# A change to a kernel

A Trainium2 kernel in raw Bass. Each change is traced through the code before it is run; then its result is given, and at the end why.

## The inputs

From the reference program:

~~~python
D_MODEL = 1024
BATCH = 1
SEQ = 1024
DEPTH = 1
DEC_BATCH = 1
DEC_SEQ = 1024
PAST_LEN = 128
D_MIX = D_MODEL
HEAD_DIM = 64
N_Q_HEADS = 8
N_KV_HEADS = 2
D_ATT = N_Q_HEADS * HEAD_DIM
D_KV = N_KV_HEADS * HEAD_DIM
D_LRU = D_MIX - D_ATT
N_LRU_BLOCKS = 8
LRU_BLOCK = D_LRU // N_LRU_BLOCKS
CONV_W = 4
CONV_PAD_LEFT = 2
LRU_C = 8.0
D_IN = D_ATT + 2 * D_KV + 2 * D_LRU
SPLITS = (D_ATT, D_ATT + D_KV, D_ATT + 2 * D_KV, D_ATT + 2 * D_KV + D_LRU)
GRID_W = 64
ROPE_THETA = 10000.0
ROPE_FREQS = HEAD_DIM // 4
Q_BLOCK = 128
N_EXPERTS = 64
TOP_K = 6
N_GROUPS = 8
TOPK_GROUPS = 4
D_EXPERT = 256
D_SHARED = 256
ROUTED_SCALE = 2.5
MOE_BLOCK = 128
N_MOD = 6
EPS = 1e-6
DN_ALPHA = (2.0 * DEPTH) ** 0.25
DN_BETA = (8.0 * DEPTH) ** -0.25
kernel_name = 'hybrid_rglru_gqa_moe_encoder'
~~~

The reference program's inputs, by name, type and shape:

~~~text
x_prompt: float32 [1, 1024, 1024]
x_sample: float32 [1, 1024, 1024]
c_prompt: float32 [1, 1024]
c_sample: float32 [1, 1024]
w_ada: float32 [1, 1024, 6144]
b_ada: float32 [1, 6144]
w_in: float32 [1, 1024, 1792]
q_norm_g: float32 [1, 64]
k_norm_g: float32 [1, 64]
conv_w: float32 [1, 4, 512]
conv_b: float32 [1, 512]
lru_wa: float32 [1, 2, 8, 64, 64]
lru_ba: float32 [1, 2, 512]
lru_wx: float32 [1, 2, 8, 64, 64]
lru_bx: float32 [1, 2, 512]
lru_lambda: float32 [1, 2, 512]
attn_out_g: float32 [1, 512]
lru_out_g: float32 [1, 512]
w_out: float32 [1, 1024, 1024]
ln1_g: float32 [1, 1024]
ln1_b: float32 [1, 1024]
w_router: float32 [1, 1024, 64]
router_bias: float32 [1, 64]
w_exp_in: float32 [1, 64, 1024, 512]
w_exp_out: float32 [1, 64, 256, 1024]
w_sh_in: float32 [1, 1024, 512]
w_sh_out: float32 [1, 256, 1024]
ln2_g: float32 [1, 1024]
ln2_b: float32 [1, 1024]
~~~

## The kernel

This version passes the check below. Parts that the changes do not touch are left out, as marked.

~~~python
from contextlib import ExitStack
import numpy as np
import concourse.bass as bass
from concourse import mybir
F32 = mybir.dt.float32
I32 = mybir.dt.int32
U32 = mybir.dt.uint32
ALU = mybir.AluOpType
ACT = mybir.ActivationFunctionType
AX = mybir.AxisListType
P = 128
D = 1024
KD = D // P
NB = 2
SEQ = 1024
T = NB * SEQ
NT = T // P
HD = 64
NQ = 8
NKV = 2
# ... lines 21 to 24 left out
KL = D_LRU // P
# ... lines 26 to 28 left out
EPS = 1e-6
# ... lines 30 to 32 left out
N_EXP = 64
# ... lines 34 to 36 left out
D_E = 256
ROUTED_SCALE = 2.5
GRID_W = 64
RING = 4
# ... lines 41 to 45 left out
    def __init__(self, eng, sem, trip=0, per=0, base=0):
        self.eng, self.sem, self.trip, self.per, self.base, self.n = eng, sem, trip, per, base, 0
# ... lines 48 to 53 left out
def front(nc, a, keep, hr, qx, cst, mod_d, lru_d, list_d, acc_d, u2_d, apart):
# ... lines 55 to 62 left out
    with ExitStack() as ctx:
        sb = lambda n, s, d=F32: ctx.enter_context(nc.sbuf_tensor("fr_" + n, s, d))
        ps = lambda n, s: ctx.enter_context(nc.psum_tensor("fr_" + n, s, F32))
        sem = lambda n: used.append(nc.alloc_semaphore("fr_" + n)) or used[-1]
        wq = sb("wq", [P, KD, D_QKV])
        wf = sb("wf", [P, 4, KD, P])
        uT = sb("uT", [P, KD, SEQ])
# ... lines 70 to 89 left out
        st = sb("stats", [P, 2, 2, 6])
# ... lines 91 to 160 left out
        def _(sp):
# ... lines 162 to 169 left out
            def features(n):
# ... lines 171 to 175 left out
                sp.dma_start(wf[:, n % 4, :, :], a["w_in"][:, col:col + P].rearrange("(k p) f -> p k f", p=P)).then_inc(wf_in[n % 4], 16)
# ... lines 177 to 180 left out
            def second(n):
# ... lines 182 to 184 left out
                sp.dma_start(w2[:, n % 6, :], a["w_ada"][k * P:(k + 1) * P, W2 + q * D:W2 + (q + 1) * D]).then_inc(w2_in[n % 6], 16)
# ... lines 186 to 196 left out
            for s in range(NB * SLOTS):
# ... lines 198 to 208 left out
                if s == 12:
                    sp.wait_ge(p2_mm, 32)
                    sp.dma_start(wq[:], a["w_in"][:, 0:D_QKV].rearrange("(k p) f -> p k f", p=P)).then_inc(wq_in, 16)
                    sp.dma_start(gain[:], a["qk_gain"].partition_broadcast(P)).then_inc(tab_in, 16)
                    sp.wait_ge(mod2_ready, 16)
                    for j in range(4):
                        sp.dma_start(mod_d[:, W2:].rearrange("b (q j f) -> j b q f", q=4, j=4)[j], mod2[32 * j:32 * j + NB, :, :]).then_inc(mod2_out, 16)
# ... lines 216 to 224 left out
        def _(pool):
# ... lines 226 to 246 left out
            nc.gpsimd.iota(fill[:, :, 0:1], [[0, 4], [1, P], [0, 1]], base=T, channel_multiplier=0).then_inc(fills, 1)
# ... lines 248 to 277 left out
        def _(act):
            def turn(g, k):
                u = turn_use[g, k]
                b, h = divmod(g, 2)
                act.wait_ge(pt_mm, u + 1)
                if g >= 2:
                    act.wait_ge(kv_mm, 4 * (h + 1))
                nc.scalar.activation(uT[:, k, h * 512:(h + 1) * 512], pT[:, u % 2, :], ACT.Identity, bias=modc[:, k, b:b + 1],
                                     scale=modc[:, KD + k, b:b + 1]).then_inc(pt_copied, 1)
            def feature(s):
# ... lines 288 to 290 left out
                if branch == 0:
                    if n:
                        act.wait_ge(xc_ready, n)
                    dst = xl[:, 2 + h * 512:2 + (h + 1) * 512]
                else:
                    if n >= 2:
                        act.wait_ge(lru_out[n % 2], 16 * (n // 2))
                    dst = gl[:, n % 2, h * 512:(h + 1) * 512]
                nc.scalar.activation(dst, pF[:, u % 2, :], ACT.Copy).then_inc(feat_copied, 1)
# ... lines 300 to 356 left out
            nc.scalar.activation(sc[:], c_[:], ACT.Silu).then_inc(silu_done, 1)
            nc.scalar.activation(sc32[:, :, 0:NB], c_[:], ACT.Silu).then_inc(silu_done, 1)
# ... lines 359 to 389 left out
        def _(dve):
# ... lines 391 to 410 left out
            def stats(n):
                x = x_of(n)
                dve.wait_ge(x_in[n % 8], 16 * (n // 8 + 1))
                for c in range(2):
                    i = nc.vector.bn_stats(st[:, n % 2, c, :], x[:, c * 512:(c + 1) * 512])
                step(i)
                passed(dve, apart)
                step(nc.vector.bn_aggr(mv[:, n % 4, :], st[:, n % 2, :, :].rearrange("p a s -> p (a s)")))
                nc.vector.tensor_scalar(ve[:, n % 4:n % 4 + 1], mv[:, n % 4, 1:2], EPS, None, ALU.add).then_inc(var_ready, 1)
# ... lines 420 to 423 left out
            def modulation():
# ... lines 425 to 428 left out
                for j in range(4):
                    m = slice(4 * j, 4 * j + 4)
                    nc.vector.scalar_tensor_tensor(modc[:, m, :], acc[:, j, :, 0:NB], float(j // 2),
                                                   bcol[:, m].unsqueeze(2).to_broadcast([P, 4, NB]), ALU.add, ALU.add).then_inc(modc_ready, 1)
# ... lines 433 to 537 left out
        def _(pe):
            def turn(g, k):
                u = turn_use[g, k]
                if k == 0:
                    pe.wait_ge(xn_ready, 4 * (g + 1))
                if u >= 2:
                    pe.wait_ge(pt_copied, u - 1)
                for j in range(4):
                    t = nc.tensor.transpose(pT[:, u % 2, j * P:(j + 1) * P], x_of(4 * g + j)[:, k * P:(k + 1) * P], ident)
                t.then_inc(pt_mm, 1)
                if k == KD - 1:
                    pe.wait_ge(pt_mm, u + 1)
                    pe.sem_inc(x_done, 1)
# ... lines 551 to 646 left out
def attention(nc, hr, mod_d, lru_d, w_out, chan_gain, qx, keep, lruT, shared, apart):
    qT, kT, v = keep
    wo, cg, cst, grow, mrow, rms = shared
    GQ = NQ // NKV
    KT = SEQ // P
# ... lines 652 to 654 left out
    with ExitStack() as ctx:
        sb = lambda n, s, d=F32: ctx.enter_context(nc.sbuf_tensor(n, s, d))
        ps = lambda n, s: ctx.enter_context(nc.psum_tensor(n, s, F32))
        sem = lambda n: used.append(nc.alloc_semaphore("at_" + n)) or used[-1]
# ... lines 659 to 675 left out
        pB = ps("at_pB", [P, 512])
        SS = 2 * P
        wo_in, gain_in, wo_folded, mods_in, once = (sem("wo_in"), sem("gain_in"), sem("wo_folded"), sem("mods_in"),
# ... lines 679 to 706 left out
        def _(sp):
# ... lines 708 to 710 left out
            for b in range(NB):
                sp.dma_start(lruT[:, :, b * SEQ:(b + 1) * SEQ], lru_d[:, b * SEQ:(b + 1) * SEQ].rearrange("(c p) t -> p c t", p=P)).then_inc(lru_in[b], 16)
# ... lines 713 to 730 left out
        def _(act):
# ... lines 732 to 737 left out
            def copy_0(n):
# ... lines 739 to 743 left out
                nc.scalar.activation(pT[:, m % 2, 0:KT // 2, at, :], pX[:, 0, :].rearrange("p (k q) -> p k q", q=P), ACT.Copy).then_inc(t0_copied, 1)
            exps(0)
            for n in range(END):
# ... lines 747 to 751 left out
                if m is not None:
# ... lines 753 to 755 left out
                    nc.scalar.activation(RR[:], pB[:, 0:2 * P].rearrange("p (i q) -> p i q", q=P), ACT.Copy).then_inc(rr_copied, 1)
                t = recurrence_tile(n, 0)
                if t is not None:
                    if t % KT == 0:
                        act.wait_ge(lru_in[t // KT], 16)
                    if t:
                        act.wait_ge(lsum_ready, t)
                    nc.scalar.activation(lsq[:], lruT[:, :, t * P:(t + 1) * P], ACT.Square).then_inc(lsq_ready, 1)
# ... lines 764 to 770 left out
        def _(dve):
# ... lines 772 to 776 left out
            def copy_1(n):
# ... lines 778 to 782 left out
                nc.vector.tensor_copy(pT[:, m % 2, KT // 2:KT, at, :], pX[:, 1, :].rearrange("p (k q) -> p k q", q=P)).then_inc(t1_copied, 1)
            def row_sums(m):
                dve.wait_ge(exp_ready, GQ * m + GQ)
# ... lines 786 to 789 left out
                nc.vector.tensor_copy(rrb[:], rr[:, at:at + GQ].rearrange("p (i g) -> p i g", g=NKV).unsqueeze(3).to_broadcast([P, 2, NKV, HD])).then_inc(rrb_ready, 1)
# ... lines 791 to 795 left out
            def fold(c):
                w, i = 1 - c // GQ, c % GQ
                if c == 0:
                    dve.wait_ge(gain_in, 16)
                    dve.wait_ge(wo_in, 16)
                    dve.wait_ge(mods_in, 16 * (1 + 2 * NB))
                nc.vector.scalar_tensor_tensor(wo[:, w, i, :], wo[:, w, i, :], cg[:, w, i:i + 1], grow[:], ALU.mult, ALU.mult).then_inc(wo_folded, 1)
            maxs(0)
            for n in range(END):
# ... lines 805 to 830 left out
                if t is not None and t < NB:
                    nc.vector.tensor_scalar(mrow[:, t, 1, :], mrow[:, t, 1, :], 1.0, None, ALU.add).then_inc(wo_folded, 1)
            dve.wait_ge(ssa_mm, NT)
            dve.wait_ge(ssl_mm, NT)
            nc.vector.tensor_scalar(var[:], pB[:, SS:SS + 2 * NT], ALPHA ** 2 / D_LRU, ALPHA ** 2 * EPS, ALU.mult, ALU.add).then_inc(var_ready, 1)
            dve.wait_ge(wo_folded, 2 * GQ + NB)
        @block.tensor
        def _(pe):
            ident, ones = cst[:, 0, :], cst[:, 2, :]
            def scores(n):
                t = n // NQ
                if n % NQ == 0 and t >= 2:
                    pe.wait_ge(q_in[t % 2], t // 2 * 32)
                if n >= 2:
                    pe.wait_ge(exp_ready, n - 1)
                i, g, b = n % NQ // 2, n % 2, t // KT
                for h in range(2):
                    rows = slice(h * HD, (h + 1) * HD)
                    q = qT[rows, i, t * P:(t + 1) * P] if h == g else qx[rows, t % 2, i, :]
                    m = nc.tensor.matmul(pS[:, n % 2, h * 512:(h + 1) * 512], q, kT[rows, b, g, :], start=True, stop=True)
                m.then_inc(s_mm, 1)
            def transposes(n):
                pe.wait_ge(exp_ready, n + 1)
                for h, (done, copied) in enumerate(((t0_mm, t0_copied), (t1_mm, t1_copied))):
# ... lines 855 to 858 left out
                    m.then_inc(done, 1)
            def values(m, part):
                if part == 0:
                    pe.wait_ge(t0_copied, GQ * (m + 1))
                    pe.wait_ge(t1_copied, GQ * (m + 1))
# ... lines 864 to 873 left out
            def row_sums(m):
# ... lines 875 to 877 left out
                for i in range(2):
                    r = nc.tensor.transpose(pB[:, i * P:(i + 1) * P], rrb[:, i, :, :].rearrange("p g d -> p (g d)"), ident)
                r.then_inc(rr_mm, 1)
            def square_sum(col, src, ready, t, done, copies):
# ... lines 882 to 884 left out
                nc.tensor.matmul(pB[:, SS + col + t:SS + col + t + 1], src[:], ones[:, 0:1], start=True, stop=True).then_inc(done, 1)
            scores(0)
            scores(1)
            for n in range(END):
                if n < HEADS:
                    transposes(n)
                if n + 2 < HEADS:
                    scores(n + 2)
                if 0 <= n // GQ - 1 < GROUPS:
                    values(n // GQ - 1, n % GQ)
                m = is_group(n, 5)
                if m is not None:
                    row_sums(m)
                t = recurrence_tile(n, 4)
                if t is not None:
                    square_sum(NT, lsum, lsum_ready, t, ssl_mm, turned(n))
                t = is_tile(n, 16)
                if t is not None:
# ... lines 903 to 905 left out
def experts(nc, ctx, u2_d, acc_d, count_d, block_d, left, weights, cst, places_left, banks, signals, apart):
    FH = 2 * D_E
    FC = D_E // P
    Q = D // 4
    S = 32
    wi, wo, g2, xg, raw, gidx, w_in, gathered, raw_in = left
    w_exp_in, w_exp_out = weights
    ident = cst[:, 0, :]
    wsi, wso, sl, hg, hT = places_left
    pL, pA, pY, pH, pG = banks
    tables_out, z_stored, z_ready = signals
    sem = lambda n: ctx.enter_context(nc.semaphore("ex_" + n))
    sidx = ctx.enter_context(nc.sbuf_tensor("ex_sidx", [P, 2], I32))
    piece = lambda flat, k, n=1: flat[:, k * 2 * P:(k + n) * 2 * P]
    xT = piece(wsi, 0, 8).rearrange("p (u k t) -> p u k t", u=2, k=KD)
    G, tokf = piece(wsi, 8, 4), piece(wsi, 12).rearrange("p (c t) -> p c t", c=2)
    tok, wgt, second = piece(wsi, 13).bitcast(I32), piece(wsi, 14), piece(wsi, 15)
    y = piece(wso, 8, 8).rearrange("p (u d) -> p u d", u=2)
    spread = piece(wso, 0, 4).rearrange("p (c g a j) -> p c g a j", c=2, g=4, a=4)
    quarter = piece(wso, 4, 4).bitcast(I32).rearrange("p (b g) -> p b g", g=4)
# ... lines 926 to 931 left out
    x_turned, h_mm, silu_ready, h_ready, g_mm, g_copied, y_mm, y_ready = (
        sem("x_turned"), sem("h_mm"), sem("silu_ready"), sem("h_ready"), sem("g_mm"), sem("g_copied"), sem("y_mm"), sem("y_ready"))
    MAXB = N_EXP + T * TOP_K // P
    def pairs(eng):
        return (eng.value_load(count_d[:, RING + N_EXP:RING + N_EXP + 1], min_val=N_EXP, max_val=MAXB) + 1) // 2
    def sync_part(sp):
        sp.sem_inc(w_in[RING - 1], 32)
        def load(r, src_in, src_out):
            sp.dma_start(wi[:, r, :, :], src_in).then_inc(w_in[r], 16)
            sp.dma_start(wo[:, r, :, :], src_out).then_inc(w_in[r], 16)
        for r in range(RING):
            if r:
                load(r, w_exp_in[r].rearrange("(k p) f -> p k f", p=P), w_exp_out[r].rearrange("(c p) d -> p c d", p=P))
                sp.wait_ge(w_in[r - 1], 32)
            sp.sem_inc(w_ready, 1)
        with sp.Fori(1, N_EXP // RING) as q:
            for r in range(RING):
                done = sp.value_load(count_d[:, bass.ds(q * RING + (r + 1), 1)], min_val=0, max_val=MAXB)
                sp.wait_ge(y_mm, done + 1)
                load(r, w_exp_in[bass.ds(q * RING + r, 1)].rearrange("a (k p) f -> p (a k) f", p=P),
                     w_exp_out[bass.ds(q * RING + r, 1)].rearrange("a (c p) d -> p (a c) d", p=P))
                sp.wait_ge(w_in[(r - 1) % RING], q * 32 + 32)
                sp.sem_inc(w_ready, 1)
        sp.wait_ge(w_in[RING - 1], (N_EXP // RING + 1) * 32)
# ... lines 956 to 996 left out
    def scalar_part(act):
        def silu(b):
            act.wait_ge(h_mm, b + 2)
            if not isinstance(b, int):
                act.wait_ge(h_ready, b)
            nc.scalar.activation(sl[:], pH[:, 0:D_E], ACT.Silu).then_inc(silu_ready, 1)
        act.wait_ge(entries_mm, 1)
        nc.scalar.activation(wgt, pA[:, 1, 0:2 * P], ACT.Copy).then_inc(entries_ready, 1)
# ... lines 1005 to 1021 left out
    def vector_part(dve):
        def turn(b, u):
            dve.wait_ge(gathered[u], (b - u) * 32 + 64)
            dve.wait_ge(h_mm, b)
            nc.vector.transpose(xT[:, u, :, :].rearrange("p k (g j) -> p g k j", g=4), xg[:, u, :, :].rearrange("p g (k i) -> p g k i", i=S)).then_inc(x_turned, 1)
        def gate(b):
            dve.wait_ge(silu_ready, b + 1)
            nc.vector.tensor_tensor(hg[:], sl[:], pH[:, D_E:FH], ALU.mult).then_inc(h_ready, 1)
        for c in range(2):
            dve.wait_ge(spread_mm, c + 1)
            nc.vector.tensor_copy(quarter[:, c * P:(c + 1) * P, :].rearrange("p b g -> p g b"), pL[:, c, :].rearrange("p (g b) -> p g b", g=4)).then_inc(quarter_ready, 1)
        turn(0, 0)
        dve.wait_ge(entries_mm, 2)
        nc.vector.tensor_scalar(second, pA[:, 0, 0:2 * P], float(SEQ) - 0.5, None, ALU.is_ge)
        nc.vector.tensor_copy(tok, pA[:, 0, 0:2 * P]).then_inc(entries_ready, 1)
        turn(1, 1)
        dve.wait_ge(entries_ready, 2)
        gate(0)
        dve.wait_ge(tables_out, 32)
        n = pairs(dve)
        with dve.Fori(0, n) as t:
            for u in range(2):
                b = t * 2 + u
                turn(b + 2, u)
                gate(b + 1)
# ... lines 1047 to 1052 left out
    def tensor_part(pe):
        pe.sem_inc(h_mm, 1)
# ... lines 1055 to 1059 left out
        for c in range(2):
            m = nc.tensor.transpose(pA[:, 1, c * P:(c + 1) * P], raw[:, c, :, 1].bitcast(F32), ident)
        m.then_inc(entries_mm, 1)
        for c in range(2):
            pe.wait_ge(spread_ready, 4 * (c + 1))
            for g in range(4):
                m = nc.tensor.transpose(pL[:, c, g * P:(g + 1) * P], spread[:, c, g, :, :].rearrange("p a j -> p (a j)"), ident)
            m.then_inc(spread_mm, 1)
        pe.wait_ge(tokf_ready, 1)
        for c in range(2):
            m = nc.tensor.transpose(pA[:, 0, c * P:(c + 1) * P], tokf[:, c, :], ident)
# ... lines 1071 to 1076 left out
        def gated(b):
            pe.wait_ge(h_ready, b + 1)
# ... lines 1079 to 1081 left out
        def first(b, u, e):
            pe.wait_ge(w_ready, e + 2)
            pe.wait_ge(x_turned, b + 1)
            if not isinstance(b, int):
                pe.wait_ge(h_ready, b)
            slot = e % RING
            for k in range(KD):
                if k == KD // 2 and not isinstance(b, int):
                    gated(b - 1)
                m = nc.tensor.matmul(pH[:], xT[:, u, k, :], wi[:, bass.ds(slot, 1), k, :].rearrange("p a f -> p (a f)"),
                                     start=(k == 0), stop=(k == KD - 1))
            m.then_inc(h_mm, 1)
# ... lines 1094 to 1114 left out
def mixing(nc, x, mod_d, w_out, weights, shared, keep, qx, lruT, u2_d, route, left, exp_weights, apart):
    wo, cg, cst, grow, mrow, rms = shared
    w_router, w_sh_in, w_sh_out, router_bias, ln1_rows, iota_d, token, quad_d = weights
    list_d, acc_d, count_d, block_d = route
    first_w, second_w, gates, xg, raw, gidx, w_in_exp, gathered, raw_in = left
    GQ = NQ // NKV
    NX = 3
    FC = D_E // P
    KT = NT // NB
    LATE = NT - 4
    with ExitStack() as ctx:
# ... lines 1126 to 1132 stand in the diff
        uT_last = qx[:].rearrange("p a i t -> p (a i) t")
        sl = sb("mx_silu", [P, D_E])
        hg = sb("mx_h", [P, D_E])
        hT = sb("mx_hT", [P, FC, P])
        g2 = sb("mx_g2", [P, D])
        half = sb("mx_half", [P, 1])
# ... lines 1139 to 1165 left out
        pL = ps("mx_pL", [P, 2, 512])
        pA = ps("mx_pA", [P, 2, 512])
        pU = ps("mx_pU", [P, 2, 512])
        pH = ps("mx_pH", [P, 512])
        pB = ps("mx_pB", [P, 512])
        late_cols = lambda i, a: lruT[:, :, (2 * (i - 1 - LATE) + a) * P:(2 * (i - 1 - LATE) + a + 1) * P]
        uT = lambda i, k: late_cols(i, k // 4)[:, k % 4, :] if LATE < i < NT else uT_last[:, k, :]
        rows = lambda i: xt[:, i % NX, :] if i < NT - 1 else g2[:]
        in_ln = lambda k: ln[:, 0, k * D_E:(k + 1) * D_E]
        silu_of = lambda i: in_ln(i - NT + 2) if NT - 2 <= i < NT else sl[:]
        gated_of = lambda i: in_ln(i - NT + 4) if NT - 2 <= i < NT else hg[:]
        bank_of = lambda i: pA[:, i - NT + 2, :] if NT - 2 <= i < NT else pH[:]
# ... lines 1178 to 1191 stand in the diff
        count_mm, tables_ready, tables_out, steps, tok0_ready = sem("count_mm"), sem("tables_ready"), sem("tables_out"), sem("dve_steps"), sem("tok0_ready")
        blocks_mm = sem("blocks_mm")
        gate_in, gate_diff, ids_in, gidx_ready = sem("gate_in"), sem("gate_diff"), sem("ids_in"), sem("gidx_ready")
        wsi_flat, wso_flat = wsi[:].rearrange("p k f -> p (k f)"), wso[:].rearrange("p b c d -> p (b c d)")
        exp_sync, exp_pool, exp_act, exp_places, exp_dve, exp_pe = experts(nc, ctx, u2_d, acc_d, count_d, block_d, left, exp_weights, cst, (wsi_flat, wso_flat, sl, hg, hT),
                                                               (pL, pA, pU, pH, pB), (tables_out, z_stored, z_ready), apart)
        block = ctx.enter_context(nc.Block())
        @block.sync
        def _(sp):
            def load_x(t):
                if t == NT - 1:
                    sp.wait_ge(wso_folded, NB * FC)
                elif t >= NX:
                    sp.wait_ge(z_stored[t % NX], 16 * (t // NX))
                sp.dma_start(rows(t), x[t * P:(t + 1) * P, :]).then_inc(x_in[t % NX], 16)
            def load_wo(c):
                if c >= 2:
                    sp.wait_ge(wo_folded, c - 1)
                sp.dma_start(stg[:, c % 2, :], w_out[:, 1 - c // GQ, c % GQ, :]).then_inc(stg_in[c % 2], 16)
            def store_z(t):
                sp.wait_ge(z_ready, t + 1)
                sp.dma_start(acc_d[t * P:(t + 1) * P, :], rows(t)).then_inc(z_stored[t % NX], 16)
            sp.dma_start(tokf[:], token).then_inc(tokf_in, 16)
            sp.dma_start(quad[:], quad_d).then_inc(tokf_in, 16)
# ... lines 1216 to 1227 stand in the diff
            load_wo(0)
            load_wo(1)
            for i in range(NT):
                if i == 1:
                    sp.wait_ge(wso_folded, FC)
                    sp.dma_start(g2[:], gate2(1)).then_inc(g2_in, 16)
# ... lines 1234 to 1248 stand in the diff
            sp.wait_ge(pl_mm, NT)
            sp.wait_ge(pa_mm, NT)
            sp.dma_start(first_w[:, 0, :, :], exp_weights[0][0].rearrange("(k p) f -> p k f", p=P)).then_inc(w_in_exp[0], 16)
            sp.dma_start(second_w[:, 0, :, :], exp_weights[1][0].rearrange("(c p) d -> p c d", p=P)).then_inc(w_in_exp[0], 16)
            for r in range(2):
                sp.wait_ge(listed[r], 16 * TOP_K * NT // 2)
# ... lines 1255 to 1259 left out
            for t in range(LATE, NT):
                store_z(t)
            sp.wait_ge(h_mm, NT)
# ... lines 1263 to 1265 left out
        def _(pool):
# ... lines 1267 to 1270 left out
            for i in range(NT + 2):
                if i < NT:
                    pool.wait_ge(var1, i + 1)
                    nc.gpsimd.tensor_tensor(sm[:, R1:R1 + 1], sm[:, V1:V1 + 1], half[:], ALU.pow).then_inc(rstd1, 1)
                    pool.wait_ge(var2, i + 1)
                    nc.gpsimd.tensor_tensor(sm[:, R2:R2 + 1], sm[:, V2:V2 + 1], half[:], ALU.pow).then_inc(rstd2, 1)
                if i >= 2:
                    pool.wait_ge(slots_ready, i - 1)
# ... lines 1279 to 1296 left out
                                             bass.IndirectOffsetOnAxis(ap=gidx[:, 0, g:g + 1].bitcast(U32), axis=0)).then_inc(gathered[0], 16)
            exp_pool(pool)
        @block.scalar
        def _(act):
            def silu_table():
# ... lines 1302 to 1309 stand in the diff
                    c.then_inc(ut_copied, 1)
                else:
                    nc.scalar.activation(uT_last, pU[:].rearrange("p a (k t) -> p (a k) t", t=P), ACT.Copy).then_inc(ut_copied, 1)
            def silu(i):
                act.wait_ge(h_mm, i)
                if i == NT - 2:
                    act.wait_ge(x1_ready, NT)
                elif i == NT:
# ... lines 1318 to 1331 stand in the diff
                silu_table()
            silu_table()
            for i in range(1, NT):
# ... lines 1335 to 1342 stand in the diff
            gated_rows(LATE + 1)
            silu(LATE + 2)
            silu(LATE + 3)
            silu(NT)
            for i in range(LATE + 2, NT + 1):
# ... lines 1348 to 1350 left out
        def _(dve):
# ... lines 1352 to 1356 left out
            def add_lru(i):
                z = rows(i)
                dve.wait_ge(pl_mm, i + 1)
                dve.wait_ge(x_in[i % NX], 16 * (i // NX + 1))
                nc.vector.scalar_tensor_tensor(z, pL[:].rearrange("p a f -> p (a f)"), rms[:, NT + i:NT + i + 1], z, ALU.mult, ALU.add).then_inc(l_added, 1)
            def add_att(i):
                z = rows(i)
                dve.wait_ge(pa_mm, i + 1)
                dve.wait_ge(l_added, i + 1)
                nc.vector.scalar_tensor_tensor(z, pA[:].rearrange("p a f -> p (a f)"), rms[:, i:i + 1], z, ALU.mult, ALU.add).then_inc(a_added, 1)
                dve.wait_ge(a_added, i + 1)
            def add_shared(i):
                z = rows(i)
                dve.wait_ge(y_mm, i + 1)
                nc.vector.scalar_tensor_tensor(z, z, ALPHA, result_of(i + 1)[:].rearrange("p a f -> p (a f)"), ALU.mult, ALU.add).then_inc(z_ready, 1)
            def fold_shared(b):
                if b == 0:
                    dve.wait_ge(w_in, 48)
                dve.wait_ge(g2_in, 16 * (b + 1))
                for c in range(FC):
                    nc.vector.tensor_tensor(wso[:, b, c, :], wso[:, b, c, :], g2[:], ALU.mult).then_inc(wso_folded, 1)
            def fold(c):
                w, j = 1 - c // GQ, c % GQ
                if c == 0:
                    dve.wait_ge(grow_in, 16)
# ... lines 1382 to 1392 stand in the diff
                if i == 0:
                    dve.wait_ge(ln_in, 16)
                z, u = rows(i), ut[:, i % 2, :]
                stats(z, 0, EPS / ALPHA ** 2, V1, var1)
                step(nc.vector.scalar_tensor_tensor(z, z, mv[:, 0, 0:1], ln[:, 0, :], ALU.subtract, ALU.mult))
# ... lines 1398 to 1415 stand in the diff
                if i == 0:
                    dve.wait_ge(r_in, 48)
                dve.wait_ge(ez_ready, i + 1)
                e = ez[:, (i + 1) % 2, :]
                step(nc.vector.tensor_scalar(e, e, 1.0, None, ALU.add))
                step(nc.vector.reciprocal(sg[:], e))
                step(nc.vector.tensor_tensor(ch[:], sg[:], rb[:], ALU.add))
# ... lines 1423 to 1432 left out
                step(nc.vector.tensor_tensor(gh[:], by_rank(iota[:, 0:N_GRP], TOP_GRP), by_item(gf[:, 0, 0:TOP_GRP], N_GRP), ALU.is_equal))
# ... lines 1434 to 1442 left out
                step(nc.vector.tensor_tensor(oh[:], by_rank(iota[:], TOP_K), by_item(gf[:, 1, 0:TOP_K], N_EXP), ALU.is_equal))
# ... lines 1444 to 1449 left out
            def ranks(i):
# ... lines 1451 to 1453 left out
                step(nc.vector.tensor_tensor(junk[:, 1, :, :], oh[:], pB[:, RNK:RNK + N_EXP].unsqueeze(1).to_broadcast([P, TOP_K, N_EXP]), ALU.mult))
# ... lines 1455 to 1462 left out
                nc.vector.tensor_copy(slots[:, r, :], rkk[:, 0:TOP_K]).then_inc(slots_ready, 1)
            def tables():
# ... lines 1465 to 1468 left out
                step(nc.vector.tensor_scalar(nblk, pL[:, 1, 0:N_EXP], 1.0 / P, 0.5 - 0.5 / P, ALU.mult, ALU.add))
# ... lines 1470 to 1486 left out
            def block_rows():
                dve.wait_ge(blocks_mm, 1)
                nc.vector.tensor_copy(block_row, pB[0:2, LOG:LOG + P]).then_inc(tables_ready, 1)
            def places():
                dve.wait_ge(gate_in, 32)
                nc.vector.tensor_tensor(gates[:, 1, :], gates[:, 1, :], gates[:, 0, :], ALU.subtract).then_inc(gate_diff, 1)
                dve.wait_ge(ids_in, 64)
# ... lines 1494 to 1505 stand in the diff
                    gate(LATE)
                if i == 0 or i == 2:
                    fold_shared(i // 2)
                if i == KT - 1:
                    for c in range(GQ, 2 * GQ):
# ... lines 1511 to 1518 left out
            gate(LATE + 1)
            gate(LATE + 2)
            tables()
            add_shared(LATE)
            gate(NT - 1)
            block_rows()
            add_shared(LATE + 1)
            places()
            exp_places(dve)
            add_shared(LATE + 2)
            add_shared(NT - 1)
            exp_dve(dve)
# ... lines 1531 to 1536 stand in the diff
                                         start=(j == 0), stop=(j == GQ - 1))
                return m
            def turn(i):
                pe.wait_ge(u2_ready, i)
                if i > 1:
                    pe.wait_ge(z_ready, min(i - 1, LATE))
                    pe.wait_ge(ut_copied, i - 1)
                for k in range(KD):
                    m = nc.tensor.transpose(pU[:, k // 4, (k % 4) * P:(k % 4 + 1) * P], ut[:, (i - 1) % 2, k * P:(k + 1) * P], ident)
                m.then_inc(ut_mm, 1)
            def shared_in(i, k0=0, k1=KD):
                if i == NT:
                    pe.wait_ge(ht_copied, LATE + 1)
                elif i > LATE + 1:
                    pe.wait_ge(a_added, NT)
                elif i > 1:
                    pe.wait_ge(ht_copied, i - 1)
# ... lines 1554 to 1571 stand in the diff
                pe.wait_ge(wso_folded, FC * ((i - 1) // KT + 1))
                if i > LATE + 1:
                    pe.wait_ge(z_ready, LATE + 2 if i == NT else LATE + 1)
                for h in range(2):
                    for c in range(FC):
                        m = nc.tensor.matmul(result_of(i)[:, h, :], hT[:, c, :], wso[:, (i - 1) // KT, c, h * 512:(h + 1) * 512], start=(c == 0), stop=(c == FC - 1))
                m.then_inc(y_mm, 1)
# ... lines 1579 to 1584 stand in the diff
                nc.tensor.matmul(pB[:, RNK:RNK + N_EXP], ones, Msum[:], start=False, stop=True).then_inc(rank_mm, 1)
            def block_experts():
# ... lines 1587 to 1622 stand in the diff
            pe.wait_ge(l_added, NT)
            logits(NT, pL[:, 0, 0:N_EXP])
            gated(LATE + 1)
            shared_out(LATE + 1)
            rank(NT - 1, NT - 1)
            shared_in(LATE + 2)
            shared_in(LATE + 3, 0, KD // 2)
            rank(NT, NT)
            nc.tensor.matmul(pL[:, 1, 0:N_EXP], ones, M[:], start=True, stop=False)
            nc.tensor.matmul(pL[:, 1, 0:N_EXP], ones, Msum[:], start=False, stop=True).then_inc(count_mm, 1)
            shared_in(LATE + 3, KD // 2, KD)
            shared_in(NT)
            block_experts()
            for i in range(LATE + 2, NT + 1):
                gated(i)
                shared_out(i)
            exp_pe(pe)
def output(nc, acc_d, ln2_rows, y_d, apart):
    with ExitStack() as ctx:
        sb = lambda n, s, d=F32: ctx.enter_context(nc.sbuf_tensor(n, s, d))
        sem = lambda n: ctx.enter_context(nc.semaphore("out_" + n))
        ln = sb("out_ln", [P, 2, D])
        half = sb("out_half", [P, 1])
        z = sb("out_z", [P, NT, D])
        junk = sb("out_junk", [P, 2, D])
# ... lines 1648 to 1653 left out
        ln_in, once, mean_ready, squared, var_ready, rstd_ready, centred, done, stored, steps = (
            sem("ln_in"), sem("once"), sem("mean_ready"), sem("squared"), sem("var_ready"), sem("rstd_ready"), sem("centred"), sem("done"),
# ... lines 1656 to 1660 left out
        def _(sp):
            for t in range(NT):
                if t == 1:
                    sp.dma_start(ln[:], ln2_rows.partition_broadcast(P)).then_inc(ln_in, 16)
                sp.dma_start(z[:, t, :], acc_d[t * P:(t + 1) * P, :]).then_inc(loaded[t], 16)
            for t in range(NT):
                sp.wait_ge(done, t + 1)
# ... lines 1668 to 1677 left out
        def _(act):
            def mean(n):
# ... lines 1680 to 1683 left out
                nc.scalar.activation(junk[:, 0, :], z[:, t, :], ACT.Copy, scale=-1.0 / D, accum_out=nmu[:, t:t + 1]).then_inc(mean_ready, 1)
# ... lines 1685 to 1698 left out
        def _(dve):
# ... lines 1700 to 1707 left out
            def variance(t):
                if t == 1:
                    nc.vector.tensor_scalar(ve[:, t:t + 1], mv[:, 1:2], EPS, None, ALU.add).then_inc(var_ready, 1)
                else:
                    dve.wait_ge(squared, turns.index(t) + 1)
                    nc.vector.tensor_scalar(ve[:, t:t + 1], sqs[:, t:t + 1], 1.0 / D, EPS, ALU.mult, ALU.add).then_inc(var_ready, 1)
# ... lines 1714 to 1716 left out
            for t in range(NT):
# ... lines 1718 to 1725 left out
                nc.vector.scalar_tensor_tensor(z[:, t, :], z[:, t, :], rstd[:, t:t + 1], ln[:, 1, :], ALU.mult, ALU.add).then_inc(done, 1)
def program(nc, a, scratch, y_d):
    mod_d = scratch("s_mod", (NB, N_MOD * D), F32)
    lru_d = scratch("s_lru", (D_LRU, T), F32)
    u2_d, acc_d = scratch("s_u2", (T + P, D), F32), scratch("s_acc", (T + P, D), F32)
# ... lines 1731 to 1734 left out
    with ExitStack() as ctx:
        sb = lambda n, s, d=F32: ctx.enter_context(nc.sbuf_tensor(n, s, d))
        keep = qT, kT, v = (sb("qT", [P, NQ // NKV, T]), sb("kT", [P, NB, NKV, SEQ // 2]), sb("v", [P, NT, NKV * HD]))
# ... lines 1738 to 1740 left out
        ring = sb("ring", [P, RING, KD, 2 * D_E])
        part = lambda k, inner: ring[:, 2 * k:2 * k + 2, :, :].rearrange("p a k f -> p (a k f)").rearrange("p (w f) -> p w f", w=inner)
        wo = part(0, 2).rearrange("p w (i d) -> p w i d", d=D)
        lruT = part(1, KL)
        cg, grow, mrow, rms = (sb("mx_cg", [P, 2, NQ // NKV]), sb("mx_grow", [P, D]), sb("mx_mrow", [P, NB, 2, D]), sb("mx_rms", [P, 2 * NT]))
        attention(nc, hr, mod_d, lru_d, a["w_out"], a["chan_gain"], qx, keep, lruT, (wo, cg, cst, grow, mrow, rms), apart)
        rows = (a["w_router"], a["w_sh_in"], a["w_sh_out"], a["router_bias"], a["ln1"], a["iota"], a["token"], a["quad"])
        first_w, second_w = ring, qT[:].rearrange("p r (c d) -> p r c d", d=D)
# ... lines 1749 to 1751 left out
        w_in = [shared.enter_context(nc.semaphore(f"ex_w_in{r}")) for r in range(RING)]
        gathered, raw_in = [shared.enter_context(nc.semaphore(f"ex_gathered{u}")) for u in range(2)], shared.enter_context(nc.semaphore("ex_raw_in"))
        left = (first_w, second_w, gates, xg, raw, gidx, w_in, gathered, raw_in)
        weights = (a["w_exp_in"], a["w_exp_out"])
        mixing(nc, a["x"], mod_d, a["w_out"], rows, (wo, cg, cst, grow, mrow, rms), keep, qx, lruT, u2_d, (list_d, acc_d, count_d, block_d), left, weights, apart)
# ... lines 1757 to 1765 left out
def layout(i):
# ... lines 1767 to 1775 left out
    out = {
        "x": np.concatenate([np.asarray(i["x_prompt"]), np.asarray(i["x_sample"])], 0).reshape(T, D),
        "cT": np.concatenate([np.asarray(i["c_prompt"]), np.asarray(i["c_sample"])], 0).reshape(NB, KD, P).transpose(2, 1, 0),
        "w_ada": w["w_ada"], "b_ada": w["b_ada"].reshape(1, -1), "b_cols": w["b_ada"][:2 * D].reshape(2 * KD, P).T, "w_in": w["w_in"],
# ... lines 1780 to 1784 left out
        "w_out": np.stack([w["w_out"][:D_ATT].reshape(NKV, G, HD, D).transpose(0, 2, 1, 3).reshape(P, G, D),
                           w["w_out"][D_ATT:].reshape(KL, P, D).transpose(1, 0, 2)], 1),
        "w_router": w["w_router"].reshape(KD, P, N_EXP).transpose(1, 0, 2), "router_bias": w["router_bias"],
        "ln1": np.stack([w["ln1_g"], w["ln1_b"]]), "ln2": np.stack([w["ln2_g"], w["ln2_b"]]),
        "w_exp_in": w["w_exp_in"].reshape(N_EXP, 4, KD, 32, 2 * D_E).transpose(0, 2, 1, 3, 4).reshape(N_EXP, D, 2 * D_E), "w_exp_out": w["w_exp_out"], "w_sh_in": w["w_sh_in"], "w_sh_out": w["w_sh_out"],
        "rope": rope_tables(),
        "consts": np.stack([np.eye(P), np.triu(np.ones((P, P)), 1), np.ones((P, P))], 1).astype(np.float32),
        "iota": np.arange(N_EXP, dtype=np.float32), "token": np.arange(P, dtype=np.float32).reshape(P, 1),
# ... lines 1793 to 1795 left out
def kernel(**inputs):
# ... lines 1797 to 1801 left out
    y = nc.dram_tensor("y", (T, D), F32, kind="ExternalOutput").ap()
    program(nc, args, lambda n, s, d: nc.dram_tensor(n, s, d, kind="Internal").ap(), y)
    got = run_bass_kernel_spmd(nc, [arrays], core_ids=[0]).results[0]["y"]
    return got[:SEQ].reshape(1, SEQ, D), got[SEQ:].reshape(1, SEQ, D)
~~~

## The check

Each version is built for the chip and then run in the instruction-level simulator with its race detector on. The run must end, and the outputs must be finite and agree with the reference within bounds. A version can fail by a data race, a semaphore race, a deadlock, NaN or inf, wrong values, a read of memory that it has not written, or a refusal by the build. The simulator fills memory that was never written with NaN and refuses most reads of bytes that still belong to an earlier tile.

## Change 1, to the kernel above

~~~diff
--- before.py
+++ after.py
@@ -1126,7 +1126,7 @@
         sb = lambda n, s, d=F32: ctx.enter_context(nc.sbuf_tensor(n, s, d))
         ps = lambda n, s: ctx.enter_context(nc.psum_tensor(n, s, F32))
         sem = lambda n: ctx.enter_context(nc.semaphore("mx_" + n))
-        wr, wsi, wso = sb("mx_wr", [P, KD, N_EXP]), sb("mx_wsi", [P, KD, 2 * D_E]), sb("mx_wso", [P, NB, D_E // P, D])
+        wsi, wso = sb("mx_wsi", [P, KD, 2 * D_E + N_EXP]), sb("mx_wso", [P, NB, D_E // P, D])
         rb, ln, iota, tokf = sb("mx_rb", [P, N_EXP]), sb("mx_ln", [P, 2, D]), sb("mx_iota", [P, N_EXP]), sb("mx_tokf", [P, 1])
         attT, stg, ut = keep[0], keep[1][:].rearrange("p b g t -> p b (g t)"), keep[2][:].rearrange("p (s n) d -> p s (n d)", s=2)
         xt = sb("mx_x", [P, NX, D])
@@ -1178,14 +1178,15 @@
         result_of = lambda i: pL if i == NT - 1 else pU
         block_row = junk[0:2, 1, 0:2, :].rearrange("p a e -> p (a e)").bitcast(I32)
         R1, R2, V1, V2 = range(4)
-        LOG, RNK = 0, 64
+        UP, LOG, RNK = 0, D_E, D_E + N_EXP
+        FIRST = N_EXP + D_E
         once, x_in, stg_in, wo_folded = sem("once"), [sem(f"x_in{s}") for s in range(NX)], [sem("stg_in0"), sem("stg_in1")], sem("wo_folded")
         grow_in, tokf_in, ln_in, w_in, r_in = sem("grow_in"), sem("tokf_in"), sem("ln_in"), sem("w_in"), sem("r_in")
         pl_mm, pa_mm, l_added, a_added = sem("pl_mm"), sem("pa_mm"), sem("l_added"), sem("a_added")
         var1, rstd1, x1_ready, z_stored, var2, rstd2, u2_ready, u2_stored = (
             sem("var1"), sem("rstd1"), sem("x1_ready"), [sem(f"z_stored{s}") for s in range(NX)], sem("var2"), sem("rstd2"), sem("u2_ready"),
             [sem("u2_stored0"), sem("u2_stored1")])
-        ut_mm, ut_copied, h_mm, silu_ready, h_ready, ht_mm, ht_copied = (sem("ut_mm"), sem("ut_copied"), sem("h_mm"), sem("silu_ready"), sem("h_ready"),
+        up_mm, ut_mm, ut_copied, h_mm, silu_ready, h_ready, ht_mm, ht_copied = (sem("up_mm"), sem("ut_mm"), sem("ut_copied"), sem("h_mm"), sem("silu_ready"), sem("h_ready"),
                                                                         sem("ht_mm"), sem("ht_copied"))
         log_mm, ez_ready, y_mm, z_ready, g2_in, wso_folded = sem("log_mm"), sem("ez_ready"), sem("y_mm"), sem("z_ready"), sem("g2_in"), sem("wso_folded")
         m_ready, rank_mm, slots_ready, listed = sem("m_ready"), sem("rank_mm"), sem("slots_ready"), [sem("listed0"), sem("listed1")]
@@ -1216,12 +1217,12 @@
             load_x(0)
             sp.dma_start(ln[:], ln1_rows.partition_broadcast(P)).then_inc(ln_in, 16)
             load_x(1)
-            sp.dma_start(wsi[:], w_sh_in.rearrange("(k p) f -> p k f", p=P)).then_inc(w_in, 16)
+            sp.dma_start(wsi[:, :, N_EXP:], w_sh_in.rearrange("(k p) f -> p k f", p=P)).then_inc(w_in, 16)
             gate2 = lambda b: mod_d[b:b + 1, 5 * D:6 * D].partition_broadcast(P)
             for b in range(NB):
                 sp.dma_start(wso[:, b, :, :], w_sh_out.rearrange("(c p) d -> p c d", p=P)).then_inc(w_in, 16)
             sp.dma_start(g2[:], gate2(0)).then_inc(g2_in, 16)
-            for dst, src in ((wr[:], w_router), (rb[:], router_bias.partition_broadcast(P)), (iota[:], iota_d.partition_broadcast(P))):
+            for dst, src in ((wsi[:, :, 0:N_EXP], w_router), (rb[:], router_bias.partition_broadcast(P)), (iota[:], iota_d.partition_broadcast(P))):
                 sp.dma_start(dst, src).then_inc(r_in, 16)
             load_x(2)
             sp.dma_start(grow[:], mod_d[1:2, 2 * D:3 * D].partition_broadcast(P)).then_inc(grow_in, 16)
@@ -1234,15 +1235,15 @@
                 if i == KT - 1:
                     for c in range(2, 6):
                         load_wo(c)
-                if 0 < i <= LATE:
-                    store_z(i - 1)
+                if 2 <= i <= LATE + 1:
+                    store_z(i - 2)
+                if i >= 2 and i + 1 < NT:
+                    load_x(i + 1)
                 sp.wait_ge(u2_ready, i + 1)
                 sp.dma_start(u2_d[i * P:(i + 1) * P, :], ut[:, i % 2, :]).then_inc(u2_stored[i % 2], 16)
                 if i == KT - 1:
                     load_wo(6)
                     load_wo(7)
-                if i and i + 2 < NT:
-                    load_x(i + 2)
                 if i == KT:
                     for b in range(NB):
                         sp.dma_start(gates[:, b, :], gate2(b)).then_inc(gate_in, 16)
@@ -1302,8 +1303,10 @@
                 nc.scalar.activation(dummy[:], cst[:, 0, 0:1], ACT.Silu)
             def turned(i):
                 act.wait_ge(ut_mm, i)
-                if i > 1:
-                    act.wait_ge(log_mm, i - 1)
+                if 1 < i <= LATE + 1:
+                    act.wait_ge(up_mm, i - 1)
+                elif i > 1:
+                    act.wait_ge(log_mm, i - 1 - LATE)
                 if LATE < i < NT:
                     for a in range(2):
                         c = nc.scalar.activation(late_cols(i, a), pU[:, a, :].rearrange("p (k t) -> p k t", t=P), ACT.Copy)
@@ -1318,14 +1321,18 @@
                     act.wait_ge(h_ready, LATE + 1)
                 elif 1 < i < NT - 2:
                     act.wait_ge(h_ready, i - 1)
-                nc.scalar.activation(silu_of(i), bank_of(i)[:, 0:D_E], ACT.Silu).then_inc(silu_ready, 1)
+                nc.scalar.activation(silu_of(i), bank_of(i)[:, N_EXP:FIRST] if i <= LATE else bank_of(i)[:, 0:D_E], ACT.Silu).then_inc(silu_ready, 1)
             def gated_rows(i):
                 act.wait_ge(ht_mm, i)
                 if i > 1:
                     act.wait_ge(y_mm, i - 1)
                 nc.scalar.activation(hT[:], bank_of(i)[:, 0:FC * P].rearrange("p (c t) -> p c t", t=P), ACT.Copy).then_inc(ht_copied, 1)
             def scores(i, logits):
-                act.wait_ge(log_mm, i)
+                if i <= LATE:
+                    act.wait_ge(h_mm, i)
+                    logits = pH[:, 0:N_EXP]
+                else:
+                    act.wait_ge(log_mm, i - LATE)
                 if i > 2:
                     act.wait_ge(m_ready, i - 2)
                 nc.scalar.activation(ez[:, i % 2, :], logits, ACT.Exp, scale=-1.0).then_inc(ez_ready, 1)
@@ -1335,8 +1342,9 @@
                 turned(i)
                 if i <= LATE:
                     silu(i)
+                scores(i, pB[:, LOG:LOG + N_EXP])
+                if i <= LATE:
                     gated_rows(i)
-                scores(i, pB[:, LOG:LOG + N_EXP])
             silu(LATE + 1)
             turned(NT)
             scores(NT, pL[:, 0, 0:N_EXP])
@@ -1382,11 +1390,13 @@
                 dve.wait_ge(stg_in[c % 2], 16 * (c // 2 + 1))
                 dve.wait_ge(pa_mm if w == 0 else pl_mm, KT)
                 nc.vector.scalar_tensor_tensor(wo[:, w, j, :], stg[:, c % 2, :], cg[:, w, j:j + 1], grow[:], ALU.mult, ALU.mult).then_inc(wo_folded, 1)
-            def stats(z, which, eps, var_col, done):
+            def stats(z, which, eps, var_col, done, amid=None):
                 for c in range(2):
                     s = nc.vector.bn_stats(st[:, c, :], z[:, c * 512:(c + 1) * 512])
                 step(s)
                 passed(dve, apart)
+                if amid is not None:
+                    gate(amid)
                 step(nc.vector.bn_aggr(mv[:, which, :], st[:].rearrange("p a s -> p (a s)")))
                 nc.vector.tensor_scalar(sm[:, var_col:var_col + 1], mv[:, which, 1:2], eps, None, ALU.add).then_inc(done, 1)
             def norms(i):
@@ -1398,18 +1408,20 @@
                 dve.wait_ge(rstd1, i + 1)
                 nc.vector.scalar_tensor_tensor(z, z, sm[:, R1:R1 + 1], ln[:, 1, :], ALU.mult, ALU.add).then_inc(x1_ready, 1)
                 dve.wait_ge(x1_ready, i + 1)
-                stats(z, 1, EPS, V2, var2)
+                stats(z, 1, EPS, V2, var2, i - 1 if 0 < i <= LATE else None)
                 if i >= 2:
                     dve.wait_ge(u2_stored[i % 2], 16 * (i // 2))
                     dve.wait_ge(ut_mm, i - 1)
                 step(nc.vector.scalar_tensor_tensor(u, z, mv[:, 1, 0:1], mrow[:, i // KT, 1, :], ALU.subtract, ALU.mult))
-                if 0 < i <= LATE:
-                    add_shared(i - 1)
                 dve.wait_ge(rstd2, i + 1)
                 nc.vector.scalar_tensor_tensor(u, u, sm[:, R2:R2 + 1], mrow[:, i // KT, 0, :], ALU.mult, ALU.add).then_inc(u2_ready, 1)
             def gate(i):
                 dve.wait_ge(silu_ready, i + 1)
-                nc.vector.tensor_tensor(gated_of(i + 1), silu_of(i + 1), bank_of(i + 1)[:, D_E:2 * D_E], ALU.mult).then_inc(h_ready, 1)
+                up = bank_of(i + 1)[:, D_E:2 * D_E]
+                if i < LATE:
+                    dve.wait_ge(up_mm, i + 1)
+                    up = pB[:, UP:UP + D_E]
+                nc.vector.tensor_tensor(gated_of(i + 1), silu_of(i + 1), up, ALU.mult).then_inc(h_ready, 1)
             def router(i):
                 by_rank = lambda a, n: a.unsqueeze(1).to_broadcast([P, n, a.shape[1]])
                 by_item = lambda a, n: a.unsqueeze(2).to_broadcast([P, a.shape[1], n])
@@ -1494,12 +1506,12 @@
                 nc.vector.tensor_scalar(gidx[:, 0, :], ids[:], 4.0, quad[:], ALU.mult, ALU.add).then_inc(gidx_ready, 1)
                 dve.wait_ge(gate_diff, 1)
             for i in range(NT):
+                if 1 < i <= LATE + 1:
+                    add_shared(i - 2)
                 add_lru(i)
                 if i == KT - 1:
                     for c in range(GQ):
                         fold(c)
-                if 0 < i <= LATE:
-                    gate(i - 1)
                 add_att(i)
                 norms(i)
                 if i == NT - 1:
@@ -1531,6 +1543,14 @@
         @block.tensor
         def _(pe):
             ident, tri, ones = cst[:, 0, :], cst[:, 1, :], cst[:, 2, :]
+            def lru_half(i, h):
+                if i and h == 0:
+                    pe.wait_ge(l_added, i)
+                if i == KT and h == 0:
+                    pe.wait_ge(wo_folded, GQ)
+                m = project(pL, 1, lruT, i, h)
+                if h:
+                    m.then_inc(pl_mm, 1)
             def project(out, which, src, i, h):
                 for j in range(GQ):
                     m = nc.tensor.matmul(out[:, h, :], src[:, j, i * P:(i + 1) * P], wo[:, which, j, h * 512:(h + 1) * 512],
@@ -1554,18 +1574,32 @@
                 else:
                     pe.wait_ge(w_in, 48)
                     pe.wait_ge(r_in, 48)
+                if i <= LATE:
+                    for k in range(KD):
+                        m = nc.tensor.matmul(pH[:, 0:FIRST], uT(i, k), wsi[:, k, 0:FIRST], start=(k == 0), stop=(k == KD - 1))
+                    m.then_inc(h_mm, 1)
+                    if i > 1:
+                        pe.wait_ge(h_ready, i - 1)
+                    if i > 2:
+                        pe.wait_ge(slots_ready, i - 2)
+                    for k in range(KD):
+                        m = nc.tensor.matmul(pB[:, UP:UP + D_E], uT(i, k), wsi[:, k, FIRST:], start=(k == 0), stop=(k == KD - 1))
+                    m.then_inc(up_mm, 1)
+                    return
                 for k in range(k0, k1):
-                    m = nc.tensor.matmul(bank_of(i), uT(i, k), wsi[:, k, :], start=(k == 0), stop=(k == KD - 1))
+                    m = nc.tensor.matmul(bank_of(i), uT(i, k), wsi[:, k, N_EXP:], start=(k == 0), stop=(k == KD - 1))
                 if k1 == KD:
                     m.then_inc(h_mm, 1)
             def gated(i):
                 pe.wait_ge(h_ready, i)
+                if i <= LATE:
+                    pe.wait_ge(ez_ready, i)
                 for c in range(FC):
                     m = nc.tensor.transpose(bank_of(i)[:, c * P:(c + 1) * P], gated_of(i)[:, c * P:(c + 1) * P], ident)
                 m.then_inc(ht_mm, 1)
             def logits(i, out):
                 for k in range(KD):
-                    m = nc.tensor.matmul(out, uT(i, k), wr[:, k, :], start=(k == 0), stop=(k == KD - 1))
+                    m = nc.tensor.matmul(out, uT(i, k), wsi[:, k, 0:N_EXP], start=(k == 0), stop=(k == KD - 1))
                 m.then_inc(log_mm, 1)
             def shared_out(i):
                 pe.wait_ge(ht_copied, i)
@@ -1579,6 +1613,7 @@
             def rank(i, read):
                 pe.wait_ge(m_ready, i)
                 pe.wait_ge(ez_ready, read)
+                pe.wait_ge(h_ready, min(read, LATE))
                 if i > 1:
                     pe.wait_ge(slots_ready, i - 1)
                 nc.tensor.matmul(pB[:, RNK:RNK + N_EXP], tri, M[:], start=True, stop=False)
@@ -1587,36 +1622,36 @@
                 pe.wait_ge(slots_ready, NT)
                 pe.wait_ge(tables_ready, 2)
                 nc.tensor.transpose(pB[0:2, LOG:LOG + P], wk[:, 0:2], ident).then_inc(blocks_mm, 1)
+            lru_half(0, 0)
+            lru_half(0, 1)
             for i in range(NT):
                 if i:
-                    pe.wait_ge(l_added, i)
-                if i == KT:
-                    pe.wait_ge(wo_folded, GQ)
-                project(pL, 1, lruT, i, 0)
-                project(pL, 1, lruT, i, 1).then_inc(pl_mm, 1)
-                if i:
-                    turn(i)
                     pe.wait_ge(a_added, i)
                 if i == KT:
                     pe.wait_ge(wo_folded, 2 * GQ)
                 project(pA, 0, attT, i, 0)
                 if i:
+                    turn(i)
+                project(pA, 0, attT, i, 1).then_inc(pa_mm, 1)
+                if i:
                     pe.wait_ge(ut_copied, i)
                 if 0 < i <= LATE:
                     shared_in(i)
-                project(pA, 0, attT, i, 1).then_inc(pa_mm, 1)
-                if 0 < i <= LATE:
+                    lru_half(i + 1, 0)
                     gated(i)
-                if i:
-                    if i > 1:
-                        pe.wait_ge(ez_ready, i - 1)
-                    if i > 2:
-                        pe.wait_ge(slots_ready, i - 2)
+                    lru_half(i + 1, 1)
+                    shared_out(i)
+                elif i:
+                    if i == LATE + 1:
+                        pe.wait_ge(h_ready, LATE)
+                    pe.wait_ge(ez_ready, i - 1)
+                    pe.wait_ge(slots_ready, i - 2)
                     logits(i, pB[:, LOG:LOG + N_EXP])
-                if 0 < i <= LATE:
-                    shared_out(i)
                 if i >= 2:
                     rank(i - 1, i)
+                if (i == 0 or i > LATE) and i + 1 < NT:
+                    lru_half(i + 1, 0)
+                    lru_half(i + 1, 1)
             shared_in(LATE + 1)
             turn(NT)
             pe.wait_ge(ut_copied, NT)
~~~

### Trace

1. Hunks in order.
 - Buffers: `wr` goes; `wsi` becomes `[P, 8, 576]`, router weights in columns 0:64.
 - Names: `UP, LOG, RNK = 0, 256, 320`, `FIRST = 320`, new semaphore `up_mm`.
 - SP loads: two destinations become slices of `wsi`.
 - SP loop: `store_z(i - 2)` and `load_x(i + 1)` move before the `u2_ready` wait.
 - ACT: `turned`, `silu`, `scores` change waits and columns; `scores` precedes `gated_rows`.
 - DVE: `gate(i-1)` moves inside the second `stats`; `add_shared(i-2)` heads the iteration; `gate` reads `pB[:, 0:256]` for `i < LATE`.
 - PE: `lru_half`; `shared_in` split into a `pH` chain of 320 columns and a `pB` chain of 256; `gated`, `logits`, `rank` altered; main loop reordered.
 Constants: NT=16, LATE=12, KT=8, KD=8, GQ=4, FC=2.

2. Space and overlay. `wr` held 8*64 floats and `wsi` grows by 8*64, so the sum is unchanged. `wsi_flat` is now 4608 wide, and the last piece used by `experts` ends at 16*256 = 4096, which is inside. Could an overlay overwrite router weights still in use? Their last reader is `logits(NT, ...)`, issued on PE before `shared_in(NT)`, the last reader of the remaining columns. `block_experts()` follows both on PE, and `block_rows` waits for `blocks_mm` before `exp_places(dve)`. The Trainium skill's TensorE page says matmuls complete in program order, so this closes.

3. First writers of `wsi`. Columns 64: come by one DMA on `w_in`, columns 0:64 by one on `r_in`. Each semaphore still totals 3*16 = 48, and `shared_in(1)` has `pe.wait_ge(w_in, 48)` and `pe.wait_ge(r_in, 48)`. Both precede every read. Closed.

4. Matmul shapes. The `pH` chain is 320 fp32 columns in one bank, the `pB` chain 256 columns, at 0:256. LOG is 256:320 and RNK 320:384; the block transpose writes 256:384 of 512. `gate` takes one PSUM input and one SBUF input. All legal.

5. Bits in `pB`. A `start=True` clears the whole bank's bits on each 32-partition quadrant its output touches, by the Trainium skill's PSUM page. Could an open group be cut? The up chain, the two-matmul rank and the logits chain are each contiguous in PE order, none interleaved in `pB`. The interrupted pairs, pA halves around `turn` and pL halves around `gated`, are whole groups in separate banks. No group is broken.

6. Conflicts on `pB`. Up chain of trip i must follow DVE's reads of the previous up and rank. `pe.wait_ge(h_ready, i - 1)` covers `gate(i-2)`; `pe.wait_ge(slots_ready, i - 2)` covers rank(i-2), issued at trip i-1. `rank(i-1, i)` then waits `h_ready, min(i, 12)`, covering `gate(i-1)`. Trip 13: `logits` waits `h_ready` 12, `ez_ready` 12, `slots_ready` 11, and rank(12,13) waits `ez_ready` 13 before writing beside LOG. Every reader is waited for.

7. Conflicts on `pH`. Trip i: ACT reads 64:320 (silu) and 0:64 (scores); PE then transposes into 0:256. `gated` waits `h_ready, i` (after `silu_ready`) and the new `ez_ready, i`. The next chain waits `ht_copied, i-1`. DVE no longer reads `pH` for i <= 12. For i=13, `shared_in(13)` writes all 512 columns after `ht_copied` 12; `silu` takes 0:256 and `gate(12)` takes 256:512 since `i < LATE` is false. The layouts agree.

8. `pU`. `shared_out(i)` leaves y there; `add_shared(i-1)` reads it at DVE trip i+1. `turn(i+1)` waits `z_ready` min(i, 12), exactly that read. At trip 13 that is `z_ready` 12, from `add_shared(11)` heading DVE trip 13. `shared_out(i)` follows `ut_copied, i`. Closed.

9. uT and `log_mm` counts. `log_mm` now rises only for i=13..16, to 4. `scores(13)` waits 1, `scores(16)` waits 4. `turned(2..13)` wait `up_mm` 1..12, which follow both chains reading the old `uT_last`; `turned(14)` waits `log_mm` 1. `turned(16)` rewrites `uT_last`, last read by `shared_in(12)`, already covered. `h_mm` still rises once per tile, to 16.

10. Row ring. SP trip 2: `store_z(0)` then `load_x(3)`, waiting `z_stored[0]` 16. Trip 13: `store_z(11)`, `load_x(14)` waiting `z_stored[2]` 64 (tiles 2, 5, 8, 11). Trip 14: `load_x(15)` into `g2` after `wso_folded` 4. Stores 0..11 in the loop, 12..15 after; loads 3..15 once each. DVE's `add_shared` likewise gives 0..11 in the loop and 12..15 after. No index is lost.

11. Deadlock in an ordinary trip i (2..12). DVE heads with `add_shared(i-2)`, needing `y_mm` i-1 from PE trip i-1. PE trip i: `a_added` i, half of pA, `turn(i)` (needs `u2_ready` i and `z_ready` i-1), then `pa_mm` i+1. DVE passes `add_att(i)` and reaches `gate(i-1)`, needing `up_mm` i, hence `slots_ready` i-2. Does DVE produce that only after `norms(i)`? The DVE lines calling `ranks` are left out. Pool's order answers: its trip i-1 waits `slots_ready` i-2 before trip i computes `rstd1` that `norms(i)` needs, and Pool is unchanged. The passing kernel must therefore produce it before `norms(i)`. No cycle.

12. Rest of that trip. `lru_half(i+1, 0)` waits `l_added` i+1, which `add_lru(i)` gives before `gate`. ACT runs turned, silu, scores, gated_rows; `scores` needs `m_ready` i-2 from an earlier router. `gated(i)` needs `h_ready` i and `ez_ready` i, neither needing later PE work. `shared_out(i)` needs `ht_copied` i, then rank is reached. The chain advances.

13. Fold at trip 7. PE `lru_half(8, 0)` waits `l_added` 8 and `wo_folded` 4. DVE's first four folds need `pl_mm` 8, from `lru_half(7)` at PE trip 6, and staged rows. SP issued `load_wo(0)` and `load_wo(1)` before its loop and issues `load_wo(2..5)` at trip 7, of which rows 2 and 3 feed them, having already issued `load_x(7)` at trip 6. The last four folds need `pa_mm` 8, given before PE's trip 8 wait for `wo_folded` 8. `load_x(8)` follows at SP trip 7. Closed.

14. Coverage of `lru_half`: 0 before the loop, 1 at trip 0, 2..13 at trips 1..12, 14 and 15 at trips 13 and 14. `pl_mm` reaches 16, needed by SP before it overwrites the ring; the remaining lruT use (late columns) precedes `h_mm` 16.

15. DVE neighbours. `gate` now sits between `bn_stats` and `bn_aggr`; `step(s)` and `passed` stand before it, and it touches neither `st` nor `mv`. `hg` reuse: `silu_ready` i follows `h_mm` i, which follows `ht_copied` i-1 and so the old transposes. `sl` reuse: `silu(i)` waits `h_ready` i-1. `u` keeps its `step` and the `rstd2` wait after `add_shared` is removed.

16. Weighing. No fault followed from the printed lines. The riskiest new access is the up half in `pB`, beside the rank columns; `pe.wait_ge(h_ready, min(read, LATE))` and the `slots_ready` wait in `shared_in` close it. Residual risk lies in left-out router and rank lines and any unseen use of `log_mm`. The forecast is a pass.

Verdict before the run: it passes the check (chance of passing: 83 in 100).

### Result

The version passed the check. It also gave the right result on a Trainium2 chip.

## Why change 1 passed

A near version failed with a data race:

~~~text
PsumBankConflict: PSUM bank conflict (core 0): Activation READ(mx_pB) and the earlier DVE READ(mx_pB) both use PSUM bank 7, partitions 0-31, and nothing orders them: the earlier instruction is DVE instruction #1081 and engine Activation is only synchronized with DVE instructions through #1068.
Prior Instruction I-9401 : DVE TensorTensor wait:S[mx_up_mm]>=1 out=[dt.float32@mx_h_set:[[256, 128], [1, 256]]] in=[dt.float32@mx_silu_set:[[256, 128], [1, 256]], dt.float32@mx_pB_set:[[512, 128], [1, 256]]] op=AluOpType.mult  update:S[mx_h_ready]++1
[cut]
~~~

From that version to this one (the hunks that bear on the fault; 5 others are left out):

~~~diff
--- before.py
+++ after.py
@@ -1321,5 +1322,5 @@
                 elif 1 < i < NT - 2:
                     act.wait_ge(h_ready, i - 1)
-                nc.scalar.activation(silu_of(i), bank_of(i)[:, 0:D_E], ACT.Silu).then_inc(silu_ready, 1)
+                nc.scalar.activation(silu_of(i), bank_of(i)[:, N_EXP:FIRST] if i <= LATE else bank_of(i)[:, 0:D_E], ACT.Silu).then_inc(silu_ready, 1)
             def gated_rows(i):
                 act.wait_ge(ht_mm, i)
@@ -1329,5 +1330,6 @@
             def scores(i, logits):
                 if i <= LATE:
-                    act.wait_ge(up_mm, i)
+                    act.wait_ge(h_mm, i)
+                    logits = pH[:, 0:N_EXP]
                 else:
                     act.wait_ge(log_mm, i - LATE)
@@ -1575,20 +1577,22 @@
                 if i <= LATE:
                     for k in range(KD):
-                        m = nc.tensor.matmul(pH[:, 0:D_E], uT(i, k), wsi[:, k, 0:D_E], start=(k == 0), stop=(k == KD - 1))
+                        m = nc.tensor.matmul(pH[:, 0:FIRST], uT(i, k), wsi[:, k, 0:FIRST], start=(k == 0), stop=(k == KD - 1))
                     m.then_inc(h_mm, 1)
                     if i > 1:
-                        pe.wait_ge(ez_ready, i - 1)
+                        pe.wait_ge(h_ready, i - 1)
                     if i > 2:
                         pe.wait_ge(slots_ready, i - 2)
                     for k in range(KD):
-                        m = nc.tensor.matmul(pB[:, 0:D_E + N_EXP], uT(i, k), wsi[:, k, D_E:], start=(k == 0), stop=(k == KD - 1))
+                        m = nc.tensor.matmul(pB[:, UP:UP + D_E], uT(i, k), wsi[:, k, FIRST:], start=(k == 0), stop=(k == KD - 1))
                     m.then_inc(up_mm, 1)
                     return
                 for k in range(k0, k1):
-                    m = nc.tensor.matmul(bank_of(i), uT(i, k), wsi[:, k, 0:2 * D_E], start=(k == 0), stop=(k == KD - 1))
+                    m = nc.tensor.matmul(bank_of(i), uT(i, k), wsi[:, k, N_EXP:], start=(k == 0), stop=(k == KD - 1))
                 if k1 == KD:
                     m.then_inc(h_mm, 1)
             def gated(i):
                 pe.wait_ge(h_ready, i)
+                if i <= LATE:
+                    pe.wait_ge(ez_ready, i)
                 for c in range(FC):
                     m = nc.tensor.transpose(bank_of(i)[:, c * P:(c + 1) * P], gated_of(i)[:, c * P:(c + 1) * P], ident)
~~~

The place most open to breaking is the router-score read by ScalarE while VectorE's gate reads the up half. In the near version one chain wrote both: `matmul(pB[:, 0:D_E + N_EXP], ...)`. `scores(i)` waited `up_mm, i`, and `gate(i-1)` waits the same count, so two engines read one bank with nothing ordering them. The message names the DVE multiply waiting `mx_up_mm` >= 1 on 256 columns of `mx_pB`, which is `gate(0)`. The ScalarE read is likely the `Exp` of `scores(1)`.

Here the logits for `i` from 1 to 12 sit in `pH[:, 0:N_EXP]`. `scores` waits `h_mm, i`; ScalarE alone reads `pH` before `gated`, whose added `ez_ready, i` holds the transposes back. `pB` is then left to VectorE.

ScalarE returns to `pB` at trip 13. Before that `logits`, PE waits `h_ready, LATE`, `ez_ready` 12 and `slots_ready` 11. `rank(12, 13)` waits `ez_ready` 13, so VectorE's next rank read comes after the score read.

The deciding rule is in the message and the Trainium skill's PSUM page: two engines may not access one bank and quadrant at once, two reads included.

The trace in hindsight. The forecast was right. Steps 6 and 7 decided it: VectorE gone from `pH` for `i` up to 12, and waits for every `pB` reader. They tested PE writes against readers and never asked ScalarE's read against VectorE's, the near version's fault, though their facts close it.

Step 1 is false in part: "`store_z(i - 2)` and `load_x(i + 1)` move before the `u2_ready` wait". Only the load moved; `store_z(i - 1)` already stood before that wait.

Steps 11 and 12 rest on left-out lines for where `ranks` and the router run. The pass settles the doubt of a cycle there, and the left-out rank reads, for this run.

To carry over. When matmul results are repacked into shared PSUM banks, list for each bank every pair of engines that touches it, two reads of disjoint columns included, and find the wait that orders each pair.
